# A change to a kernel

A Trainium2 kernel in raw Bass. Each change is traced through the code before it is run; then its result is given, and at the end why.

## The inputs

From the reference program:

~~~python
D_MODEL = 1024
BATCH = 1
SEQ = 256
DEPTH = 2
MEM_LEN = 256
XA_HEADS = 4
XA_HEAD_DIM = D_MODEL // XA_HEADS
D_FF = 256 * ((8 * D_MODEL // 3 + 255) // 256)
BRANCH_W = D_MODEL // 2
S5_GROUP = 16
S5_GROUPS = BRANCH_W // S5_GROUP
S5_STATE = 64
LRU_HEADS = 8
LRU_HEAD_DIM = BRANCH_W // LRU_HEADS
LRU_CONV = 4
LRU_C = 8.0
RW_HEAD_DIM = 64
RW_HEADS = BRANCH_W // RW_HEAD_DIM
RW_DECAY_RANK = 64
RW_A_RANK = 64
RW_GATE_RANK = 128
RW_COLS = 3 * BRANCH_W + RW_DECAY_RANK + RW_A_RANK + RW_GATE_RANK
N_BRANCH = 3
IN_COLS = BRANCH_W + 2 * BRANCH_W + RW_COLS + N_BRANCH * D_MODEL
IN_SPLITS = [BRANCH_W, 2 * BRANCH_W, 3 * BRANCH_W, 3 * BRANCH_W + RW_COLS]
RW_SPLITS = [BRANCH_W, 2 * BRANCH_W, 3 * BRANCH_W, 3 * BRANCH_W + RW_DECAY_RANK,
             3 * BRANCH_W + RW_DECAY_RANK + RW_A_RANK]
ALPHA = (2 * DEPTH) ** 0.25
BETA = (8 * DEPTH) ** -0.25
LN_EPS = 1e-5
RW_GN_EPS = 64e-5
kernel_name = "hybrid_s5_rglru_rwkv7_deepnorm_trunk"
~~~

The reference program's inputs, by name, type and shape:

~~~text
x: float32 [1, 256, 1024]
mem: float32 [1, 256, 1024]
ffn1_wg: float32 [2, 1024, 2816]
ffn1_wu: float32 [2, 1024, 2816]
ffn1_wd: float32 [2, 2816, 1024]
ln1_g: float32 [2, 1024]
ln1_b: float32 [2, 1024]
w_in: float32 [2, 1024, 6400]
s5_lam_re: float32 [2, 32, 64]
s5_lam_im: float32 [2, 32, 64]
s5_log_dt: float32 [2, 32]
s5_b_re: float32 [2, 32, 64, 16]
s5_b_im: float32 [2, 32, 64, 16]
s5_c_re: float32 [2, 32, 16, 64]
s5_c_im: float32 [2, 32, 16, 64]
s5_d: float32 [2, 512]
s5_glu_w1: float32 [2, 512, 1024]
s5_glu_w2: float32 [2, 512, 1024]
lru_conv_w: float32 [2, 4, 512]
lru_conv_b: float32 [2, 512]
lru_wa: float32 [2, 8, 64, 64]
lru_ba: float32 [2, 512]
lru_wx: float32 [2, 8, 64, 64]
lru_bx: float32 [2, 512]
lru_lambda: float32 [2, 512]
lru_w_out: float32 [2, 512, 1024]
rw_mu: float32 [2, 1792]
rw_w0: float32 [2, 512]
rw_w_up: float32 [2, 64, 512]
rw_a0: float32 [2, 512]
rw_a_up: float32 [2, 64, 512]
rw_g_up: float32 [2, 128, 512]
rw_k_k: float32 [2, 512]
rw_k_a: float32 [2, 512]
rw_r_k: float32 [2, 8, 64]
rw_ln_g: float32 [2, 512]
rw_ln_b: float32 [2, 512]
rw_w_out: float32 [2, 512, 1024]
mix_w_out: float32 [2, 1024, 1024]
ln2_g: float32 [2, 1024]
ln2_b: float32 [2, 1024]
xa_wq: float32 [2, 1024, 1024]
xa_wkv: float32 [2, 1024, 2048]
xa_wo: float32 [2, 1024, 1024]
ln3_g: float32 [2, 1024]
ln3_b: float32 [2, 1024]
ffn2_wg: float32 [2, 1024, 2816]
ffn2_wu: float32 [2, 1024, 2816]
ffn2_wd: float32 [2, 2816, 1024]
ln4_g: float32 [2, 1024]
ln4_b: float32 [2, 1024]
~~~

## The kernel

This version passes the check below. Parts that the changes do not touch are left out, as marked.

~~~python
from contextlib import ExitStack
import concourse.bass as bass
import numpy as np
from concourse import mybir
ALU = mybir.AluOpType
ACT = mybir.ActivationFunctionType
AX = mybir.AxisListType
F32 = mybir.dt.float32
F32R = mybir.dt.float32r
P = 128
D = 1024
T = 256
M = 256
L = 2
F = 2816
W = 512
NF = F // P
# ... lines 18 to 23 stand in the diff
NQ = NW * NC
XH = 4
RW0 = 3 * W
RWT = 14
# ... lines 28 to 37 left out
TWO_PI = 2.0 * np.pi
# ... lines 39 to 50 left out
    at, where = start, {}
# ... lines 52 to 78 left out
    return c
def ffn_items(i):
# ... lines 81 to 86 stand in the diff
            out.append((f"d{i}", j - 1))
    return out + [(f"d{i}", NF // 2 - 1)]
def plan():
    zs = [("z", j) for j in (0, 1, 6, 7, 8, 9, 10, 11, 12, 2, 3, 4, 5)]
    mid = [("gate", j) for j in range(4)] + [("w1", 0), ("w2", 0), ("w1", 1), ("w2", 1)]
# ... lines 92 to 102 stand in the diff
INDEX = {x: n for n, x in enumerate(PIECES)}
PLAIN = ("w1", "w2", "lru", "rw")
# ... lines 105 to 115 left out
ZORD = [x[1] for x in PLAN if x[0] == "z"]
def trunk(nc, io, consts, out):
    with ExitStack() as ctx:
# ... lines 119 to 129 left out
        def sem(name, n=None):
            s = nc.alloc_semaphore(name)
            per_layer[s.name] = n
            return s
        def at(s, n):
            return s, layer[0] * per_layer[s.name] + n
# ... lines 136 to 141 left out
        reg_a, a_at = sb("region_a", 6144)
        reg_r, r_at = sb("region_r", 8192)
        reg_z, _ = sb("region_z", 4 * T + RWT * (T + 1) + 4 * (T + 3) + 4 * T + 6)
        work, w_at = sb("work", 10240)
# ... lines 146 to 150 left out
        bT, _ = sb("s5_b", 2 * NW * P)
        cT, _ = sb("s5_c", 2 * NW * P)
        def view(region, at, *dims):
            n = 1
            for d in dims:
                n *= d
            v = region[:, at:at + n]
            if len(dims) == 1:
                return v
            names = "abcd"[:len(dims)]
            return v.rearrange(f"p ({' '.join(names)}) -> p {' '.join(names)}",
                               **{x: d for x, d in zip(names[1:], dims[1:])})
        def const(name):
            a, n = CCOL[name]
            return cst[:, a:a + n]
# ... lines 166 to 170 left out
        def pc(name, k=0, n=1):
            a = (PCOL_A if name in PCOL_A else PCOL_B)[name][0]
            return pcol[:, a + k:a + k + n]
# ... lines 174 to 177 left out
        merged = view(reg_a, 2048, ND, T)
        BK = view(reg_a, 4096, NW, NC, 2, C)
# ... lines 180 to 187 stand in the diff
        memT = [rounded("memT_hi", r_at, 0, ND, M), rounded("memT_lo", r_at, 2048, ND, M)]
# ... lines 189 to 194 stand in the diff
        lx = view(reg_z, LX_AT, NW, T + 3)
        ly = view(reg_z, LX_AT + NW * (T + 3), NW, T)
# ... lines 197 to 205 stand in the diff
        tmpB = view(reg_z, 3072, NQ, C)
        yT = view(reg_z, 1024, NW, T)
# ... lines 208 to 217 left out
        S0 = [view(reg_a, 5376 + 256 * i, NW, C) for i in range(2)]
        lnbc = view(work, 0, 2, D)
# ... lines 220 to 233 stand in the diff
        glu = view(work, 9216, NW, T)
        mtmp = view(reg_a, 4096, NW, T)
        col = {}
        used = [0]
        def small_cols(name, n):
            col[name] = small[:, used[0]:used[0] + n]
            used[0] += n
            return col[name]
# ... lines 242 to 244 left out
        nbias = [small_cols(f"nbias{t}", 1) for t in range(NT)]
        rstd = [small_cols(f"rstd{t}", 1) for t in range(NT)]
# ... lines 247 to 259 stand in the diff
                return banks[b][:, :]
            return banks[b][:, :].rearrange(f"p ({' '.join(names)}) -> p {' '.join(names)}",
                                            **{x: d for x, d in zip(names[1:], dims[1:])})
        def rota(kind, j, b=0):
            return ROTA_AT[((kind, j), b)] % 4
# ... lines 265 to 276 left out
        s_hh = sem("hidden_hi", NF)
        s_hl = sem("hidden_lo", NF)
# ... lines 279 to 289 left out
        s_silu = sem("silu_done", NF)
        s_h = sem("hidden_done", NF)
# ... lines 292 to 300 left out
        s_xTa = sem("xT_from_act", 8)
        s_xTd = sem("xT_from_dve", 8)
# ... lines 303 to 319 stand in the diff
        s_lg = sem("lru_gates_product", 2)
        s_lga = sem("lru_gates_act", 12)
# ... lines 322 to 390 left out
        def released(item, b):
            kind, j = item
            if kind in ("g0", "u0"):
                return s_h, j + 1
            if kind in ("g1", "u1"):
# ... lines 396 to 403 stand in the diff
                return s_z, ZORD.index(j) + 1
            if kind == "gate":
# ... lines 406 to 441 left out
        def number(kind, j, m, l=None):
# ... lines 443 to 451 left out
        def split_index(kind, j, m=1, ahead=0, l=None, further=True):
# ... lines 453 to 463 left out
            def mark(self, ins, s):
                ins.then_inc(s, 1)
                self.n[s.name] = self.n.get(s.name, 0) + 1
                return self.n[s.name]
            def then(self, ins, s=None):
                s = s or self.chain
                self.eng.wait_ge(s, self.mark(ins, s))
        block = ctx.enter_context(nc.Block())
        @block.sync
        def _(sp):
# ... lines 474 to 512 left out
            def piece(l, n):
# ... lines 514 to 518 left out
                sp.dma_start(slot(raw, n % RAW, nk, cols), src).then_inc(s_w[n % RAW], 16)
            for l in range(L):
                params = parameters(l)
                if l == 0:
# ... lines 523 to 525 left out
                    for n in range(RAW, len(PIECES)):
                        piece(0, n)
                        for dst, src, s in params[4 * (n - RAW):4 * (n - RAW + 1)]:
                            sp.dma_start(dst, src).then_inc(s, 16)
                else:
                    for n in range(len(PIECES)):
                        piece(l, n)
                        for dst, src, s in params[4 * n:4 * n + 4]:
                            sp.dma_start(dst, src).then_inc(s, 16)
# ... lines 535 to 539 left out
        def _(pe):
            mm = nc.tensor.matmul
            def claim(kind, j, b=0):
                r = ROTA_AT[((kind, j), b)]
                if r >= 4:
                    pe.wait_ge(*at(*released(*ROTA[r - 4])))
                elif layer[0]:
                    s, v = released(*max((x for x in ROTA if ROTA_AT[x] % 4 == r), key=ROTA_AT.get))
                    pe.wait_ge(*at(s, v - per_layer[s.name]))
                return banks[r % 4]
# ... lines 550 to 629 left out
            def ffn(i):
                for kind, j in ffn_items(i):
                    if kind[0] in "gu":
                        if kind[0] == "g" and j == 0 and (i or layer[0]):
# ... lines 634 to 639 stand in the diff
                        pe.wait_ge(*at(s_dtx, 1))
# ... lines 641 to 643 left out
                    else:
                        if j == 0 and (i or layer[0]):
                            pe.wait_ge(*at(s_lny, 3 * NT * i))
                        pe.wait_ge(*at(s_hl, i * (NF // 2) + j + 1))
                        by_token(kind, j, hT, j == 0, j == NF // 2 - 1)
            def ln_turn(n, between=None):
                def turn(t, d):
                    return nc.tensor.transpose(banks[4 + d // 2][:, (d % 2) * T + t * P:(d % 2) * T + (t + 1) * P],
                                               xtok[:, t, d * P:(d + 1) * P], ident)
                pe.wait_ge(*at(s_lny, NT * n + NT))
                pe.wait_ge(*at(s_lnxa, NT * n + 1))
                for d in range(ND):
                    last = turn(0, d)
                last.then_inc(s_lnT, 1)
                if between:
                    between()
                pe.wait_ge(*at(s_lnx, n + 1))
                for b in (2, 3, 0, 1):
                    if b == 0:
# ... lines 663 to 675 stand in the diff
                    last = nc.tensor.transpose(banks[d // 2][:, (d % 2) * T + t * P:(d % 2) * T + (t + 1) * P],
                                               xtok[:, t, d * P:(d + 1) * P], ident)
            last.then_inc(s_preT, 1)
            pe.wait_ge(s_preX, 2)
# ... lines 680 to 730 stand in the diff
                pe.wait_ge(*at(s_y5d, NW))
                pe.wait_ge(*at(s_sq, 1))
                for h in range(2):
# ... lines 734 to 740 stand in the diff
                        pe.wait_ge(*at(s_nrm, 1))
# ... lines 742 to 919 left out
                by_channel("k", 0, memT, lambda b: pe.wait_ge(*at(s_memTl, b + 1)))
# ... lines 921 to 952 left out
                            last = nc.tensor.transpose(banks[rota("attn", h)][:, m * T + t * P:m * T + (t + 1) * P],
                                                       attn_p[:, h, t, m * P:(m + 1) * P], ident)
# ... lines 955 to 994 left out
        def _(act):
            st = Steps(act, c_act)
            def f(o, i, func, **kw):
                return nc.scalar.activation(o, i, func, **kw)
# ... lines 999 to 1022 left out
            def silu(i, j):
                hi_to(f"u{i}", j, 0)
                done_chunk(act, f"g{i}", j)
                if layer[0] or i * (NF // 2) + j >= 2:
                    act.wait_ge(*at(s_h, i * (NF // 2) + j - 1))
                st.mark(f(sil[j % 2], banks[rota(f"g{i}", j)][:, :], ACT.Silu), s_silu)
            def hidden_hi(i, j):
                hi_to(f"u{i}", j, 1, ahead=2)
                act.wait_ge(*at(s_h, i * (NF // 2) + j + 1))
                if j >= HELD:
                    done_chunk(act, f"d{i}", j - HELD)
                at_j = held("d", j)
# ... lines 1035 to 1041 stand in the diff
                st.mark(f(cosT[:, sl, :], rot[1], ACT.Sin, scale=-float(np.pi), bias=HALF_PI), s_rots)
            act.wait_ge(s_preT, 1)
# ... lines 1044 to 1047 left out
            f(xT[0][:, 0:4, :], xf[:, 0:4, :], ACT.Copy).then_inc(s_preA, 1)
            for l in range(L):
                layer[0] = l
                def prep1():
                    act.wait_ge(*at(s_pcol, 1))
                    st.mark(f(dt_, pc("log_dt", 0, NS), ACT.Exp), s_p2)
                    act.wait_ge(*at(s_p1, 1))
                    st.mark(f(u_, alam, ACT.Exp, scale=-1.0), s_p2)
                def prep2():
                    act.wait_ge(*at(s_p1, 2))
                    st.mark(f(rho, xr, ACT.Exp), s_p2)
                    st.mark(f(th, xr, ACT.Tanh, scale=0.5), s_p2)
                def prep3():
# ... lines 1061 to 1074 stand in the diff
                    for g in steps.get(j, ()):
# ... lines 1076 to 1082 stand in the diff
                    if n == 1:
                        act.wait_ge(*at(s_yrw, 1))
                    for k, x in enumerate("gb"):
                        act.dma_start(lnbc[:, k, :], io[f"ln{n + 1}_{x}"][l].unsqueeze(0).to_broadcast([P, D]))\
                            .then_inc(s_lnw, 16)
# ... lines 1088 to 1108 stand in the diff
                def gate_evac(j):
                    done_chunk(act, "gate", j)
# ... lines 1111 to 1139 left out
                for t in range(NW):
                    act.wait_ge(*at(s_y5d, t + 1))
# ... lines 1142 to 1162 left out
                def glu_sigmoid(j):
                    done_chunk(act, "w2", j)
                    for b in range(2):
                        if j:
                            act.wait_ge(*at(s_m, b + 1))
                        else:
                            act.wait_ge(*at(s_bon, 1))
# ... lines 1170 to 1176 stand in the diff
                for b in range(2):
                    st.mark(f(SV[C:P, :, 2 * b:2 * b + 2, :], bank(4 + b, 4, 2, C)[C:P], ACT.Copy), s_toke)
# ... lines 1179 to 1258 left out
                def softmax_exp(h):
                    act.wait_ge(*at(s_mx, h + 1))
                    for t in range(NT):
                        k = NT * h + t
                        ins = f(attn_p[:, h, t, :], banks[rota("attn", h)][:, t * M:(t + 1) * M], ACT.Exp, bias=nmax[:, k:k + 1],
                                scale=1.0 / 16.0, accum_out=rsum[:, k:k + 1])
# ... lines 1265 to 1320 left out
        def _(dve):
            st = Steps(dve, c_dve)
            v = nc.vector
            tt, ts, stt = v.tensor_tensor, v.tensor_scalar, v.scalar_tensor_tensor
            lo_at = [0]
            def lo_to(kind, j, m=1, ahead=0, l=None, further=True):
                while lo_at[0] <= split_index(kind, j, m, ahead, l, further):
                    i = lo_at[0]
                    if LO_AT[SPLITS[i]][0] == "dve":
                        dve.wait_ge(s_hi, i + 1)
                        n = SPLITS[i]
                        st.mark(tt(lo_flat(n), raw_flat(n), hi_flat(i), ALU.subtract), s_lo["dve"])
                    lo_at[0] += 1
            def ln(n, kind, j, scale, after, within=(), between=()):
# ... lines 1335 to 1371 left out
                for b in range(2, 4):
                    sl = slice(2 * b, 2 * b + 2)
                    st.then(affine(xf, b))
                    st.mark(tt(xT[1][:, sl, :], xf[:, sl, :], xT[0][:, sl, :], ALU.subtract), s_xTd)
            def hidden(i, j):
                lo_to(f"u{i}", j, 1, 1)
                dve.wait_ge(*at(s_silu, i * (NF // 2) + j + 1))
                if layer[0] or i * (NF // 2) + j >= 2:
                    dve.wait_ge(*at(s_hl, i * (NF // 2) + j - 1))
# ... lines 1381 to 1389 left out
            tt(xT[1][:, 4:8, :], xf[:, 4:8, :], xT[0][:, 4:8, :], ALU.subtract).then_inc(s_preX, 1)
# ... lines 1391 to 1397 left out
            def prep_a():
# ... lines 1399 to 1402 left out
                st.then(ts(rnd, ang, 1.0 / TWO_PI, MAGIC, ALU.mult, ALU.add))
                st.then(ts(rnd, rnd, MAGIC, None, ALU.subtract))
# ... lines 1405 to 1411 stand in the diff
                st.then(v.reciprocal(w_, w_))
                st.then(tt(w_, w_, u_, ALU.mult))
# ... lines 1414 to 1424 left out
            def prep_b():
# ... lines 1426 to 1431 left out
                st.then(stt(nre, t1, -2.0, t2, ALU.mult, ALU.add))
# ... lines 1433 to 1438 stand in the diff
                st.then(v.reciprocal(den, den))
# ... lines 1440 to 1443 left out
                st.then(tt(fr, t1, den, ALU.mult))
# ... lines 1445 to 1455 stand in the diff
                st.then(ts(rot[1], rot[1], MAGIC, None, ALU.subtract))
                st.then(tt(rot[0], rot[0], rot[1], ALU.subtract), s_rot)
# ... lines 1458 to 1464 stand in the diff
                st.then(stt(rot[2], sinT[:, sl, :], -2.0, sinT[:, sl, :], ALU.mult, ALU.mult))
                st.then(stt(sinT[:, sl, :], sinT[:, sl, :], 2.0, cosT[:, sl, :], ALU.mult, ALU.mult), s_rot)
                st.then(ts(cosT[:, sl, :], rot[2], 1.0, None, ALU.add), s_rot)
            for l in range(L):
                layer[0] = l
                for j in range(NF // 2):
                    lo_to("g0", j, 0)
                    if j == 2:
# ... lines 1473 to 1514 stand in the diff
                    for t in range(n):
# ... lines 1516 to 1527 left out
                dve.wait_ge(*at(s_z, 9))
# ... lines 1529 to 1534 stand in the diff
                shift(6, 2)
# ... lines 1536 to 1580 left out
                dve.wait_ge(*at(s_y5d, NW))
# ... lines 1582 to 1601 left out
                def merge(k):
                    j, b = (k % 4) // 2, k % 2
                    sl = slice(2 * (k % 4), 2 * (k % 4) + 2)
# ... lines 1605 to 1616 left out
                    st.then(tt(merged[:, sl, :], merged[:, sl, :], tmp, ALU.add), s_m)
# ... lines 1618 to 1624 stand in the diff
                for b in range(2, 4):
                    st.mark(v.tensor_copy(SV[C:P, :, 2 * b:2 * b + 2, :], bank(4 + b, 4, 2, C)[C:P]), s_tokv)
                G4 = G.rearrange("p (q h) s -> p q h s", h=2)
                for g in range(4):
                    dve.wait_ge(*at(s_G, g + 1))
                    for par in range(2):
                        st.mark(tt(G4[:, 4 * g:4 * g + 4, par, :], bank(4 + 2 * (g % 2) + par, 4, P),
                                   const("maskG").unsqueeze(1).to_broadcast([P, 4, P]), ALU.mult), s_Ge)
# ... lines 1633 to 1639 stand in the diff
                        src = bank(4 + 2 * par + hf, 8, C)[r]
# ... lines 1641 to 1648 left out
                for b in range(2):
                    sl = slice(8 * b, 8 * b + 8)
# ... lines 1651 to 1658 left out
                for i in range(5):
                    for b in range(2):
                        dve.wait_ge(*at(s_WY, 2 * i + b + 1))
                        m = const(f"off{2 << i}").unsqueeze(1).to_broadcast([P, 8, C])
                        sl = slice(8 * b, 8 * b + 8)
# ... lines 1664 to 1672 left out
                for c in range(NC):
# ... lines 1674 to 1677 left out
                    if c < NC - 1:
                        dve.wait_ge(*at(s_Sn, c + 1))
                        pcb = pC[:, :, c:c + 1].to_broadcast([P, NW, C])
                        src, new = bank(7, 2, NW, C)[:, 0], S0[(c + 1) % 2]
# ... lines 1682 to 1693 left out
                for b in range(4):
                    dve.wait_ge(*at(s_memTe, b + 1))
                    sl = slice(2 * b, 2 * b + 2)
# ... lines 1697 to 1710 left out
                def merged_lo(j):
                    dve.wait_ge(*at(s_mh, j + 1))
                    sl = slice(2 * j, 2 * j + 2)
# ... lines 1714 to 1732 left out
                    st.then(v.tensor_reduce(nmax[:, k], bank(rota("attn", h), NT, M), AX.X, ALU.max))
# ... lines 1734 to 1742 left out
                def o_evac(h):
                    dve.wait_ge(*at(s_o, h + 1))
                    dve.wait_ge(*at(s_oh, h + 1))
                    sl = slice(2 * h, 2 * h + 2)
# ... lines 1747 to 1777 left out
        def _(pool):
# ... lines 1779 to 1784 stand in the diff
                if first:
# ... lines 1786 to 1796 left out
                for b in range(2):
                    pool.wait_ge(*at(s_xTa, 2 * n + b + 1))
                    sl = slice(2 * b, 2 * b + 2)
# ... lines 1800 to 1812 left out
            def hidden_lo(i, j):
                pool.wait_ge(*at(s_hh, i * (NF // 2) + j + 1))
                at_j = held("d", j)
                hi, lo = (x[:, at_j:at_j + 2, :].rearrange("p a t -> p (a t)") for x in hT)
                st.mark(tt(lo, htmp[j % 2], hi, ALU.subtract), s_hl)
            pool.wait_ge(s_preA, 2)
            tt(xT[1][:, 0:4, :], xf[:, 0:4, :], xT[0][:, 0:4, :], ALU.subtract).then_inc(s_preX, 1)
            pool.wait_ge(s_preX, 2)
            piece_lo("g0", 0, 0, 0)
            for l in range(L):
# ... lines 1823 to 1826 left out
                g.tensor_copy(prow[r0:r0 + NS, 0, :].rearrange("s (g q) -> s g q", g=2),
                              dt_raw[r0:r0 + NS, :].unsqueeze(2).to_broadcast([NS, 2, 64])).then_inc(s_dtx, 1)
                pool.wait_ge(*at(s_dtx, 1))
# ... lines 1830 to 1872 stand in the diff
                pool.wait_ge(*at(s_ops, 1))
# ... lines 1874 to 1877 left out
                for i in range(6):
# ... lines 1879 to 1881 left out
                    for b in range(2):
                        sl = slice(8 * b, 8 * b + 8)
# ... lines 1884 to 1924 left out
~~~

## The check

Each version is built for the chip and then run in the instruction-level simulator with its race detector on. The run must end, and the outputs must be finite and agree with the reference within bounds. A version can fail by a data race, a semaphore race, a deadlock, NaN or inf, wrong values, a read of memory that it has not written, or a refusal by the build. The simulator fills memory that was never written with NaN and refuses most reads of bytes that still belong to an earlier tile.

## Change 1, to the kernel above

~~~diff
--- before.py
+++ after.py
@@ -18,6 +18,7 @@
 ND = D // P
 NW = W // P
 NT = T // P
+H = T // 2
 NS = 16
 C = 64
 NC = T // C
@@ -81,6 +82,8 @@
     out = []
     for j in range(NF // 2):
         out += [(f"g{i}", j), (f"u{i}", j)]
+        if i == 0 and j == 8:
+            out.append(("cT", 0))
         if i == 0 and j == 1:
             out.append(("rowsT", 0))
         if j >= 1:
@@ -92,11 +95,12 @@
     mid += [("gate", j) for j in range(4, 8)] + [("lru", 0), ("lru", 1)] + [("gate", j) for j in range(8, 12)]
     mid += [("memT", 0)] + [("k", j) for j in range(4)] + [("v", 0), ("rw", 0), ("rw", 1), ("v", 1)]
     mid += [("mix", j) for j in range(4)] + [("v", 2), ("v", 3)]
-    out = ffn_items(0) + [("bcT", 0)] + zs + mid + [("q", j) for j in range(4)] + [("attn", h) for h in range(XH)]
+    zs = [zs[0], ("k0", 0)] + zs[1:5] + [("s5o", 0)] + zs[5:7] + [("s5o", 1)] + zs[7:9] + [("s5o", 2)] + zs[9:] + [("s5o", 3)]
+    out = ffn_items(0) + [("bT", 0)] + zs + mid + [("q", j) for j in range(4)] + [("attn", h) for h in range(XH)]
     return out + [("wo", j) for j in range(4)] + ffn_items(1)
-BANKS_OF = {"rowsT": 1, "memT": 4, "bcT": 4, "g0": 1, "u0": 1, "g1": 1, "u1": 1, "z": 1, "gate": 1, "w1": 2, "w2": 2,
+BANKS_OF = {"rowsT": 1, "memT": 4, "cT": 2, "bT": 4, "k0": 1, "s5o": 1, "g0": 1, "u0": 1, "g1": 1, "u1": 1, "z": 1, "gate": 1, "w1": 2, "w2": 2,
             "lru": 2, "rw": 2, "k": 1, "v": 1, "q": 1, "attn": 1}
-NOT_WEIGHTS = ("attn", "rowsT", "bcT", "memT")
+NOT_WEIGHTS = ("attn", "rowsT", "cT", "bT", "k0", "s5o", "memT")
 PLAN = plan()
 FFN_KINDS = "gud"
 PIECES = [(kind, j, m) for kind, j in PLAN if kind not in NOT_WEIGHTS for m in range(2)]
@@ -180,8 +184,12 @@
         attn_p = view(reg_a, 0, XH, NT, M)
         attn_pT = view(reg_a, 2048, XH, 2, T)
         oT = [rounded("oT_hi", a_at, 4096, ND, T), rounded("oT_lo", w_at, 8192, ND, T)]
-        cosT = view(reg_r, 0, NS, T)
-        sinT = view(reg_r, 4096, NS, T)
+        cosT = view(reg_r, 0, NS, H)
+        sinT = view(reg_r, 2048, NS, H)
+        bT1 = reg_r[:, 4096:5120]
+        cT1 = reg_r[:, 5120:6144]
+        cN = [view(reg_r, 6144 + 512 * i, NW, P) for i in range(2)]
+        k0T = view(reg_r, 7168, NW, 32)
         G = view(reg_r, 0, NQ * 2, P)
         BKtok = view(reg_r, 4096, NQ, P)
         SV = view(reg_r, 6144, NC, 8, C)
@@ -189,6 +197,7 @@
         kmT = view(reg_r, 4096, ND, M)
         vm = view(reg_r, 6144, 2, D)
         zu = view(reg_z, 0, NW, T)
+        zu2 = view(reg_z, 0, NW, H, 2)
         zrw = view(reg_z, 1024, RWT, T + 1)
         V_AT = 1024 + 8 * (T + 1)
         LX_AT = 1024 + RWT * (T + 1)
@@ -197,9 +206,9 @@
         memtok = view(reg_z, LX_AT, 2, D)
         b_raw = [view(reg_z, 256 * i, NS, 16) for i in range(2)]
         c_raw = [view(reg_z, 512 + 256 * i, NW, C) for i in range(2)]
-        b_bd = [view(reg_z, 1024 + 512 * i, NW, P) for i in range(2)]
+        b_bd = [view(reg_a, 2048 + 512 * i, NW, P) for i in range(4)]
         c_bd = [view(reg_z, 2048 + 512 * i, NW, P) for i in range(2)]
-        rot = [view(reg_z, 3072 + 1024 * i, 4, T) for i in range(3)]
+        rot = [view(reg_z, 3072 + 1024 * i, NS // 2, H) for i in range(3)]
         prow = view(reg_z, 6144, 2, P)
         Wst = view(reg_z, 1024, NQ, C)
         Ysb = view(reg_z, 2048, NQ, C)
@@ -220,14 +229,14 @@
         sil = [view(work, 4096 + 512 * i, 512) for i in range(2)]
         htmp = [view(work, 5120 + 512 * i, 512) for i in range(2)]
         bt_tmp = [view(work, 8192 + 256 * i, NS, 16) for i in range(2)]
+        c_tmp = [view(work, 8704 + 512 * i, NS, 32) for i in range(2)]
         xf = view(work, 6144, ND, T)
         qT = view(work, 4096, ND, T)
         merged_r = [rounded("merged_hi", w_at, 5120, ND, T), rounded("merged_lo", w_at, 7168, ND, T)]
-        s5m = view(work, 0, 2, 2, T)
-        s5v = view(work, 1024, 2, T)
-        s5z = [view(work, 1536 + 512 * i, 2, T) for i in range(2)]
-        s5n = view(work, 2560, 2, 2, T)
-        s5s = [view(work, 3584 + 512 * i, 2, T) for i in range(2)]
+        s5m = view(work, 0, 2, 2, 2, H)
+        s5w = view(work, 1024, 2, 2, H)
+        s5z = view(work, 1536, 2, 2, H)
+        s5n = [[view(work, (2048, 6144)[i] + 1024 * b, 2, 2, 2, H) for b in range(2)] for i in range(2)]
         kk = view(work, 3072, NW, T)
         kk_sq = view(work, 0, NW, T)
         kk_norm = view(work, 1024, NW, T)
@@ -247,13 +256,16 @@
         dt_, xr, rho, th, em, den = (small_cols(n, NS) for n in ("dt", "xr", "rho", "th", "em", "den"))
         ang, rnd, phi, s1, c1, aab = (small_cols(n, NS) for n in ("ang", "rnd", "phi", "s1", "c1", "aab"))
         nre, nim, fr, fi, t1, t2 = (small_cols(n, NS) for n in ("nre", "nim", "fr", "fi", "t1", "t2"))
+        lbr, rho2, fr1, fi1 = (small_cols(n, NS) for n in ("lbr", "rho2", "fr1", "fi1"))
         dt_raw = small_cols("dt_raw", 2)
         u_, w_, w2_, pl = (small_cols(n, NW) for n in ("u", "w", "w2", "pl"))
         sp8, sp8n, omka, alam = (small_cols(n, NW) for n in ("sp8", "sp8n", "omka", "alam"))
         pC = small_cols("pC", NQ).rearrange("p (t c) -> p t c", t=NW)
         nmax, rsum, rinv = (small_cols(n, 2 * XH) for n in ("nmax", "rsum", "rinv"))
         assert used[0] <= 512
-        banks = [ctx.enter_context(nc.psum_tensor(f"bank{b}", [P, 512], F32)) for b in range(8)]
+        banks = [ctx.enter_context(nc.psum_tensor(f"bank{b}", [P, 512], F32)) for b in range(4)]
+        upper = ctx.enter_context(nc.psum_tensor("banks4to7", [P, 2048], F32))
+        banks += [upper[:, 512 * b:512 * b + 512] for b in range(4)]
         def bank(b, *dims):
             names = "abcd"[:len(dims)]
             if len(dims) <= 1:
@@ -303,17 +315,18 @@
         s_xg = sem("x_tok_gain_applied", 16)
         s_p1 = sem("prep_dve", 4)
         s_p2 = sem("prep_act", 6)
-        s_p3 = sem("prep_pool", 5)
-        s_bcT = sem("bc_turned", 4)
-        s_bce = sem("bc_evac_act", 4)
-        s_rot = sem("rotation_dve", 16)
-        s_rots = sem("rotation_act", 8)
+        s_p3 = sem("prep_pool", 7)
+        s_bcT = sem("bc_turned", 6)
+        s_bce = sem("bc_evac_act", 7)
+        s_rot = sem("rotation_dve", 8)
+        s_rots = sem("rotation_act", 4)
         s_z = sem("z_evacuated", 13)
-        s_bu = sem("s5_bu", 16)
-        s_fwd = sem("s5_rotated", 16)
-        s_scan = sem("s5_scanned", 16)
-        s_back = sem("s5_rotated_back", 16)
-        s_y5 = sem("s5_y", 16)
+        s_k0 = sem("s5_k0_product", 1)
+        s_c1 = sem("s5_c_next", 2)
+        s_bu = sem("s5_bu", 8)
+        s_fwd = sem("s5_rotated", 8)
+        s_back = sem("s5_rotated_back", 8)
+        s_y5 = sem("s5_y", 4)
         s_y5d = sem("s5_y_plus_du", 4)
         s_ys5 = sem("s5_gelu", 4)
         s_conv = sem("lru_conv", 4)
@@ -396,8 +409,14 @@
                 return s_h, NF // 2 + j + 1
             if kind == "rowsT":
                 return s_pcol, 1
-            if kind == "bcT":
-                return (s_bce, b + 1)
+            if kind == "cT":
+                return s_bce, b + 1
+            if kind == "bT":
+                return s_bce, 2 + b + 1
+            if kind == "k0":
+                return s_bce, 7
+            if kind == "s5o":
+                return s_y5d, j + 1
             if kind == "memT":
                 return s_memTl, b + 1
             if kind == "z":
@@ -634,6 +653,8 @@
                             first_chunk(kind, j, 2 if i else -1)
                         else:
                             by_channel(kind, j, xT)
+                    elif kind == "cT":
+                        turn_bc("cT", (0, 1))
                     elif kind == "rowsT":
                         o = claim("rowsT", 0)
                         pe.wait_ge(*at(s_par, 16 * N_PAR_DMA))
@@ -663,13 +684,22 @@
                         pe.wait_ge(*at(s_lnxa, NT * n + 2))
                     turn(1, 2 * b)
                     turn(1, 2 * b + 1).then_inc(s_lnT, 1)
-            def turn_bc(bs):
+            def turn_bc(kind, bs):
                 for b in bs:
-                    o, src = claim("bcT", 0, b), (b_bd + c_bd)[b]
-                    pe.wait_ge(*at(s_p3, b + 1))
+                    o, src = claim(kind, 0, b), (c_bd if kind == "cT" else b_bd)[b]
+                    pe.wait_ge(*at(s_p3, b + 1 + (2 if kind == "bT" else 0)))
                     for t in range(NW):
                         last = nc.tensor.transpose(o[:, t * P:(t + 1) * P], src[:, t, :], ident)
                     last.then_inc(s_bcT, 1)
+            def s5_k0():
+                o = claim("k0", 0)
+                for t in range(NW):
+                    for i in range(2):
+                        for q in range(4):
+                            c = slice(32 * q, 32 * q + 32)
+                            last = mm(o[c, 32 * t:32 * t + 32], b_bd[i][:, t, c], view(cT, 512 * i, NW, P)[:, t, c],
+                                      start=(t == 0 and i == 0), stop=(i == 1), skip_group_check=True)
+                last.then_inc(s_k0, 1)
             pe.wait_ge(s_pre, 32)
             for t in range(NT):
                 for d in range(ND):
@@ -680,51 +710,68 @@
             for l in range(L):
                 layer[0] = l
                 ffn(0)
-                turn_bc((0, 1))
-                ln_turn(0, lambda: turn_bc((2, 3)))
+                turn_bc("bT", (0, 1))
+                ln_turn(0, lambda: turn_bc("bT", (2, 3)))
                 zq = list(ZORD)
                 def z_chunk():
                     if len(zq) == len(ZORD):
                         first_chunk("z", zq.pop(0), 0)
                     else:
                         by_channel("z", zq.pop(0), xT)
-                def s5_in(s):
-                    t, q = s // 4, s % 4
-                    if s == 0:
+                def s5_in(t):
+                    if t == 0:
                         pe.wait_ge(*at(s_z, 2))
-                        pe.wait_ge(*at(s_bce, 4))
+                        pe.wait_ge(*at(s_bce, 6))
                         pe.wait_ge(*at(s_lny, 2))
-                    if s >= 2:
-                        pe.wait_ge(*at(s_fwd, s - 1))
-                    o = bank(4 + s % 2, 2, T)
+                    else:
+                        pe.wait_ge(*at(s_fwd, 2 * t))
                     for i in range(2):
-                        last = mm(o[:, i, :], view(bT, 512 * i, NW, P)[32 * q:32 * q + 32, t, :],
-                                  zu[32 * q:32 * q + 32, t, :], start=True, stop=True)
-                    last.then_inc(s_bu, 1)
-                def s5_out(s):
-                    t, q = s // 4, s % 4
-                    if q == 0 and t >= 2:
-                        pe.wait_ge(*at(s_y5d, t - 1))
-                    pe.wait_ge(*at(s_back, s + 1))
-                    o = banks[6 + t % 2][32 * q:32 * q + 32, 0:T]
-                    for i in range(2):
-                        last = mm(o, view(cT, 512 * i, NW, P)[:, t, 32 * q:32 * q + 32], s5s[s % 2][:, i, :],
-                                  start=(i == 0), stop=(i == 1))
+                        for j, w in enumerate((bT1, bT)):
+                            for q in range(4):
+                                r = slice(32 * q, 32 * q + 32)
+                                last = mm(banks[4 + q][:, H * i:H * i + H], view(w, 512 * i, NW, P)[r, t, :],
+                                          zu2[r, t, :, j], start=(j == 0), stop=(j == 1))
+                                if i == 1 and j == 1 and q >= 2:
+                                    last.then_inc(s_bu, 1)
+                def s5_out(t):
+                    if t == 0:
+                        pe.wait_ge(*at(s_bce, 7))
+                        pe.wait_ge(*at(s_c1, 2))
+                    pe.wait_ge(*at(s_back, 2 * t + 2))
+                    o = claim("s5o", t)[:, 0:T].rearrange("p (j k) -> p j k", j=2)
+                    def term(j, at_k, n, w, c, i, stop=False):
+                        for q in range(4):
+                            r = slice(32 * q, 32 * q + 32)
+                            last = mm(o[r, j, at_k:at_k + n], w[:, t, r], s5n[t % 2][q % 2][:, c, q // 2, i, 0:n],
+                                      start=False, stop=stop, skip_group_check=True)
+                        return last
+                    for q in range(4):
+                        r = slice(32 * q, 32 * q + 32)
+                        mm(o[r, 0, :], k0T[r, t, :], zu2[r, t, :, 0], start=True, stop=False, skip_group_check=True)
+                    for j in range(2):
+                        at_k, n = (1, H - 1) if j == 0 else (0, H)
+                        cr, ci = (view((cT1, cT)[j], 512 * i, NW, P) for i in range(2))
+                        term(j, at_k, n, cr, 0, 0)
+                        term(j, at_k, n, cN[1 - j], 1, 1)
+                        term(j, at_k, n, ci, 1, 0)
+                        last = term(j, at_k, n, ci, 0, 1, True)
                     last.then_inc(s_y5, 1)
                 z_chunk()
+                s5_k0()
                 z_chunk()
                 s5_in(0)
-                s5_in(1)
-                for s in range(NS):
-                    if s % 2 == 0:
+                for step in (("in", 1), None, ("out", 0), ("in", 2), None, ("out", 1), ("in", 3), None, ("out", 2), None):
+                    if step is None or step[0] == "in" and step[1] == 1:
                         z_chunk()
-                    if s >= 1:
-                        s5_out(s - 1)
-                    if s + 2 < NS:
-                        s5_in(s + 2)
+                    if step is None:
+                        z_chunk()
+                    elif step[0] == "in":
+                        s5_in(step[1])
+                    else:
+                        s5_out(step[1])
                 while zq:
                     z_chunk()
-                s5_out(NS - 1)
+                s5_out(NW - 1)
                 def gate(j):
                     by_channel("gate", j, xT)
                 gate(0)
@@ -734,7 +781,7 @@
                     last = mm(banks[6 + h][:, :], const("heads"), kk_sq[:, 2 * h:2 * h + 2, :], start=True, stop=True)
                 last.then_inc(s_ss, 1)
                 pe.wait_ge(*at(s_conv, NW))
-                pe.wait_ge(*at(s_fwd, NS))
+                pe.wait_ge(*at(s_fwd, 8))
                 for g in range(2):
                     if g == 1:
                         half_chunk("gate", 1, 0, xT)
@@ -1035,7 +1082,7 @@
                 st.mark(f(hT[0][:, at_j:at_j + 2, :].rearrange("p a t -> p (a t)"), htmp[j % 2], ACT.Copy), s_hh)
             def rotation(q, *piece):
                 act.wait_ge(*at(s_rot, 4 * q + 1))
-                sl = slice(4 * q, 4 * q + 4)
+                sl = slice(8 * q, 8 * q + 8)
                 st.mark(f(sinT[:, sl, :], rot[0], ACT.Sin, scale=float(np.pi)), s_rots)
                 hi_to(*piece)
                 act.wait_ge(*at(s_rot, 4 * q + 2))
@@ -1061,14 +1108,19 @@
                     act.wait_ge(*at(s_p1, 3))
                     st.mark(f(s1, ang, ACT.Sin, scale=0.5), s_p2)
                     st.mark(f(c1, aab, ACT.Sin, scale=-0.5, bias=HALF_PI), s_p2)
-                def prep_evac(bs):
+                def prep_evac(kind, bs):
                     for b in bs:
-                        dst = view(bT if b < 2 else cT, 512 * (b % 2), 512)
-                        act.wait_ge(*at(s_bcT, b + 1))
-                        ins = f(dst, banks[rota("bcT", 0, b)][:, :], ACT.Copy, scale=-1.0 if b == 3 else 1.0)
+                        o = banks[rota(kind, 0, b)][:, :]
+                        act.wait_ge(*at(s_bcT, b + 1 + (2 if kind == "bT" else 0)))
+                        if kind == "bT":
+                            ins = f(view(bT if b < 2 else bT1, 512 * (b % 2), 512), o, ACT.Copy)
+                        else:
+                            ins = f(view(cT, 512 * b, 512), o, ACT.Copy, scale=-1.0 if b else 1.0)
+                            if b == 0:
+                                ins = f(cN[0].rearrange("p t c -> p (t c)"), o, ACT.Copy, scale=-1.0)
                         st.mark(ins, s_bce)
                 steps = {2: [prep1], 4: [prep2, prep3], 5: [lambda: rotation(0, "u0", 5, 0)],
-                         7: [lambda: rotation(1, "u0", 7, 0)], 9: [lambda: rotation(2, "u0", 9, 0)]}
+                         7: [lambda: rotation(1, "u0", 7, 0)], 9: [lambda: prep_evac("cT", (0, 1))]}
                 for j in range(NF // 2):
                     if j in steps:
                         hi_to("g0", j)
@@ -1076,7 +1128,6 @@
                         g()
                     silu(0, j)
                     hidden_hi(0, j)
-                rotation(3, "d0", NF // 2 - 1, 0)
                 def ln_weights(n):
                     if n or layer[0]:
                         act.wait_ge(*at(s_xg, 2 * NT * n))
@@ -1088,21 +1139,24 @@
                 ln_weights(0)
                 hi_to("z", ZORD[0], 0, further=False)
                 normalise(0, 0)
-                prep_evac((0, 1))
+                prep_evac("bT", (0, 1))
                 hi_to("z", ZORD[0], further=False)
                 normalise(0, 1)
                 ln(0)
-                prep_evac((2, 3))
+                prep_evac("bT", (2, 3))
                 dst = {0: zu[:, 0:2, :], 1: zu[:, 2:4, :], 2: lx[:, 0:2, 3:], 3: lx[:, 2:4, 3:],
                        4: ly[:, 0:2, :], 5: ly[:, 2:4, :]}
                 dst.update({6 + k: zrw[:, 2 * k:2 * k + 2, 1:] for k in range(7)})
-                act.wait_ge(*at(s_bce, 4))
-                act.wait_ge(*at(s_rot, 16))
+                act.wait_ge(*at(s_bce, 6))
+                act.wait_ge(*at(s_rot, 8))
                 for j in ZORD:
                     hi_to("z", j, ahead=1)
                     done_chunk(act, "z", j)
                     func = ACT.Gelu_apprx_tanh if j in (4, 5) else ACT.Copy
                     st.mark(f(dst[j], bank(rota("z", j), 2, T), func), s_z)
+                    if j == ZORD[0]:
+                        act.wait_ge(*at(s_k0, 1))
+                        st.mark(f(k0T.rearrange("p t c -> p (t c)"), banks[rota("k0", 0)][:, 0:P], ACT.Copy), s_bce)
                 hi_to("gate", 0)
                 act.wait_ge(*at(s_kk, 1))
                 st.mark(f(kk_sq, kk, ACT.Square), s_sq)
@@ -1170,7 +1224,7 @@
                         st.mark(f(glu[:, 2 * b:2 * b + 2, :], bank(rota("w2", j, b), 2, T), ACT.Sigmoid), s_glu)
                 glu_sigmoid(0)
                 act.wait_ge(*at(s_tok, 1))
-                act.wait_ge(*at(s_back, NS))
+                act.wait_ge(*at(s_back, 8))
                 for b in range(2):
                     st.mark(f(BKtok[:, 4 * b:4 * b + 4, :], bank(4 + b, 4, P), ACT.Copy), s_toke)
                 act.wait_ge(*at(s_tok, 2))
@@ -1405,7 +1459,7 @@
                 for part in (PI_A, PI_B, PI_C):
                     st.then(stt(ang, rnd, -part, ang, ALU.mult, ALU.add))
                 st.then(stt(aab, ang, -1.0, ang, ALU.mult, ALU.max), s_p1)
-                st.then(ts(phi, ang, 1.0 / TWO_PI, None, ALU.mult))
+                st.then(ts(phi, ang, 2.0 / TWO_PI, None, ALU.mult))
                 lo_to("g0", 3)
                 dve.wait_ge(*at(s_p2, 2))
                 st.then(ts(w_, u_, 2.0, None, ALU.add))
@@ -1433,6 +1487,8 @@
                 st.then(stt(t1, s1, 2.0, c1, ALU.mult, ALU.mult))
                 lo_to("u0", 5)
                 st.then(tt(nim, rho, t1, ALU.mult))
+                st.then(ts(lbr, nre, 1.0, None, ALU.add))
+                st.then(tt(rho2, rho, rho, ALU.mult))
                 st.then(tt(t1, lre, lre, ALU.mult))
                 st.then(tt(t2, lim, lim, ALU.mult))
                 st.then(tt(den, t1, t2, ALU.add))
@@ -1445,11 +1501,17 @@
                 st.then(tt(t1, nim, lre, ALU.mult))
                 st.then(tt(t2, nre, lim, ALU.mult))
                 st.then(tt(t1, t1, t2, ALU.subtract))
-                st.then(tt(fi, t1, den, ALU.mult), s_p1)
+                st.then(tt(fi, t1, den, ALU.mult))
+                st.then(tt(t1, fr, lbr, ALU.mult))
+                st.then(tt(t2, fi, nim, ALU.mult))
+                st.then(tt(fr1, t1, t2, ALU.subtract))
+                st.then(tt(t1, fr, nim, ALU.mult))
+                st.then(tt(t2, fi, lbr, ALU.mult))
+                st.then(tt(fi1, t1, t2, ALU.add), s_p1)
             def rotation_angle(q):
-                j, sl = 2 * q + 4, slice(4 * q, 4 * q + 4)
-                time = const("time").unsqueeze(1).to_broadcast([P, 4, T])
-                turns = phi[:, sl].unsqueeze(2).to_broadcast([P, 4, T])
+                j, sl = 2 * q + 4, slice(8 * q, 8 * q + 8)
+                time = const("time")[:, 0:H].unsqueeze(1).to_broadcast([P, 8, H])
+                turns = phi[:, sl].unsqueeze(2).to_broadcast([P, 8, H])
                 st.then(tt(rot[0], time, turns, ALU.mult))
                 st.then(ts(rot[1], rot[0], MAGIC, None, ALU.add))
                 lo_to("g0", j)
@@ -1458,7 +1520,7 @@
                 lo_to("u0", j, 0)
                 st.then(stt(rot[1], rot[0], -1.0, rot[0], ALU.mult, ALU.max), s_rot)
             def rotation_combine(q, before, within):
-                sl = slice(4 * q, 4 * q + 4)
+                sl = slice(8 * q, 8 * q + 8)
                 lo_to(*before)
                 lo_to(*within)
                 dve.wait_ge(*at(s_rots, 2 * q + 2))
@@ -1473,42 +1535,50 @@
                         prep()
                     if j == 3:
                         prep_a()
-                    if j in (4, 6, 8, 10):
+                    if j in (4, 6):
                         rotation_angle((j - 4) // 2)
-                    if j in (5, 7, 9):
+                    if j in (5, 7):
                         rotation_combine((j - 5) // 2, ("g0", j), ("u0", j, 0))
                     if j == 5:
                         prep_b()
                     hidden(0, j)
-                rotation_combine(3, ("d0", NF // 2 - 2), ("d0", NF // 2 - 1, 0))
                 lo_to("d0", NF // 2 - 1, further=False)
                 ln(0, "d0", NF // 2 - 1, 0.5 / ALPHA, [("z", ZORD[0])])
-                def s5_forward(s):
-                    dve.wait_ge(*at(s_bu, s + 1))
-                    src = bank(4 + s % 2, 2, T)
-                    cs = cosT[:, s:s + 1, :].to_broadcast([P, 2, T])
-                    sn = sinT[:, s:s + 1, :].to_broadcast([P, 2, T])
-                    tt(s5m[:, 0, :, :], src, cs, ALU.mult)
-                    st.then(tt(s5m[:, 1, :, :], src, sn, ALU.mult), s_fwd)
-                    tt(s5v[:, 0, :], s5m[:, 0, 0, :], s5m[:, 1, 1, :], ALU.add)
-                    st.then(tt(s5v[:, 1, :], s5m[:, 0, 1, :], s5m[:, 1, 0, :], ALU.subtract))
-                    if s >= 2:
-                        dve.wait_ge(*at(s_back, s - 1))
-                    for i in range(2):
-                        ins = v.tensor_tensor_scan(s5z[s % 2][:, i, :], rho[:, s:s + 1].to_broadcast([P, T]),
-                                                   s5v[:, i, :], 0.0, ALU.mult, ALU.add)
-                    st.then(ins, s_scan)
+                def s5_half(t, b, piece):
+                    sl = slice(4 * t + b, 4 * t + b + 3, 2)
+                    cs, sn = (x[:, sl, :].unsqueeze(2).to_broadcast([P, 2, 2, H]) for x in (cosT, sinT))
+                    src = upper[:, :].rearrange("p (h b c) -> p h b c", h=2, b=2)[:, :, b, 0:T]\
+                        .rearrange("p h (i k) -> p h i k", i=2)
+                    dve.wait_ge(*at(s_bu, 2 * t + b + 1))
+                    tt(s5m[:, 0], src, cs, ALU.mult)
+                    st.then(tt(s5m[:, 1], src, sn, ALU.mult), s_fwd)
+                    if b == 1 and t >= 2:
+                        s5_skip(t - 2)
+                    tt(s5w[:, :, 0, :], s5m[:, 0, :, 0, :], s5m[:, 1, :, 1, :], ALU.add)
+                    st.then(tt(s5w[:, :, 1, :], s5m[:, 0, :, 1, :], s5m[:, 1, :, 0, :], ALU.subtract))
+                    for h in range(2):
+                        s = 4 * t + b + 2 * h
+                        for i in range(2):
+                            ins = v.tensor_tensor_scan(s5z[:, h, i, :], rho2[:, s:s + 1].to_broadcast([P, H]),
+                                                       s5w[:, h, i, :], 0.0, ALU.mult, ALU.add)
+                    st.then(ins)
+                    lo_to(*piece)
+                    if t >= 2:
+                        dve.wait_ge(*at(s_y5, t - 1))
+                    n = s5n[t % 2][b]
+                    tt(n[:, 0], s5z, cs, ALU.mult)
+                    st.mark(tt(n[:, 1], s5z, sn, ALU.mult), s_back)
                 def s5_skip(t):
-                    dve.wait_ge(*at(s_y5, 4 * t + 4))
-                    st.then(stt(zu[:, t, :], zu[:, t, :], pc("s5_d", t), banks[6 + t % 2][:, 0:T], ALU.mult, ALU.add),
-                            s_y5d)
+                    dve.wait_ge(*at(s_y5, t + 1))
+                    u = zu2[:, t].rearrange("p k j -> p j k")
+                    y = banks[rota("s5o", t)][:, 0:T].rearrange("p (j k) -> p j k", j=2)
+                    st.then(stt(u, u, pc("s5_d", t), y, ALU.mult, ALU.add), s_y5d)
                 lo_to("z", ZORD[1])
                 dve.wait_ge(*at(s_xg, 2 * NT))
-                for s in range(NS):
-                    lo_to("z", ZORD[2 + s // 2], s % 2)
-                    s5_forward(s)
-                    if s >= 6 and s % 4 == 2:
-                        s5_skip((s - 6) // 4)
+                for t in range(NW):
+                    for b in range(2):
+                        lo_to("z", ZORD[2 + 2 * t + b], 0)
+                        s5_half(t, b, ("z", ZORD[2 + 2 * t + b]))
                 def shift(a, n):
                     before = wk[6][:, 0:n, :]
                     st.then(tt(before, zrw[:, a:a + n, 0:T], zrw[:, a:a + n, 1:T + 1], ALU.subtract))
@@ -1529,6 +1599,7 @@
                 dve.wait_ge(*at(s_zz, 2))
                 lo_to("z", ZORD[10], 0)
                 shift(12, 2)
+                s5_skip(2)
                 lo_to("z", ZORD[10])
                 shift(4, 2)
                 lo_to("z", ZORD[11], 0)
@@ -1618,7 +1689,6 @@
                 merge(0)
                 merge(1)
                 dve.wait_ge(*at(s_tok, 1))
-                dve.wait_ge(*at(s_back, NS))
                 for b in range(2, 4):
                     st.mark(v.tensor_copy(BKtok[:, 4 * b:4 * b + 4, :], bank(4 + b, 4, P)), s_tokv)
                 dve.wait_ge(*at(s_tok, 2))
@@ -1633,7 +1703,7 @@
                 merge(2)
                 merge(3)
                 dve.wait_ge(*at(s_N, 1))
-                dve.wait_ge(*at(s_p3, 5))
+                dve.wait_ge(*at(s_p3, 7))
                 for par in range(2):
                     r = slice(C * par, C * par + C)
                     for hf in range(2):
@@ -1779,6 +1849,7 @@
             st = Steps(pool, c_pool)
             g = nc.gpsimd
             tt = g.tensor_tensor
+            g.memset(reg_r[:, 7296:8192], 0.0)
             g.memset(wgate[:, :], 0.0).then_inc(s_zero, 1)
             def ln(n, first=None):
                 final = n == 3 and layer[0] == L - 1
@@ -1830,43 +1901,43 @@
                 for j in range(5):
                     hidden_lo(0, j)
                 pool.wait_ge(*at(s_raw, 16 * 13))
-                pool.wait_ge(*at(s_p1, 4))
                 half_s, half_c = const("half_state"), const("half_chan")
-                frb, fib = (x.unsqueeze(2).to_broadcast([P, NS, 16]) for x in (fr, fi))
-                for i in range(2):
-                    a, b = (frb, fib) if i == 0 else (fib, frb)
-                    st.then(tt(bt_tmp[0], b_raw[0], a, ALU.mult))
-                    st.then(tt(bt_tmp[1], b_raw[1], b, ALU.mult))
-                    st.then(tt(bt_tmp[0], bt_tmp[0], bt_tmp[1], ALU.subtract if i == 0 else ALU.add))
-                    for h in range(2):
-                        dst = b_bd[i].rearrange("p t (s h c) -> p (t s) h c", s=4, h=2)[:, :, h, :]
-                        ins = tt(dst, bt_tmp[0], half_s[:, h:h + 1].unsqueeze(2).to_broadcast([P, NS, 16]), ALU.mult)
-                    st.then(ins, s_p3)
-                    hidden_lo(0, 5 + i)
                 for i in range(2):
                     for h in range(2):
                         ins = tt(c_bd[i][:, :, 64 * h:64 * h + 64], c_raw[i],
                                  half_c[:, h:h + 1].unsqueeze(2).to_broadcast([P, NW, C]), ALU.mult)
                     st.then(ins, s_p3)
-                    hidden_lo(0, 7 + i)
-                for j in range(9, NF // 2):
-                    hidden_lo(0, j)
+                hidden_lo(0, 5)
+                pool.wait_ge(*at(s_p1, 4))
+                frb, fib, fr1b, fi1b = (x.unsqueeze(2).to_broadcast([P, NS, 16]) for x in (fr, fi, fr1, fi1))
+                for i in range(4):
+                    a, b = ((frb, fib), (fib, frb), (fr1b, fi1b), (fi1b, fr1b))[i]
+                    st.then(tt(bt_tmp[0], b_raw[0], a, ALU.mult))
+                    st.then(tt(bt_tmp[1], b_raw[1], b, ALU.mult))
+                    st.then(tt(bt_tmp[0], bt_tmp[0], bt_tmp[1], ALU.add if i % 2 else ALU.subtract))
+                    for h in range(2):
+                        dst = b_bd[i].rearrange("p t (s h c) -> p (t s) h c", s=4, h=2)[:, :, h, :]
+                        ins = tt(dst, bt_tmp[0], half_s[:, h:h + 1].unsqueeze(2).to_broadcast([P, NS, 16]), ALU.mult)
+                    st.then(ins, s_p3)
+                    hidden_lo(0, 6 + i)
+                pool.wait_ge(*at(s_bce, 2))
+                lr, li = (x.unsqueeze(2).to_broadcast([P, NS, 32]) for x in (lbr, nim))
+                cr, ci = (view(cT, 512 * i, NS, 32) for i in range(2))
+                o_re, o_im = (cT1[:, 512 * i:512 * i + 512].rearrange("p (s c) -> p s c", s=NS) for i in range(2))
+                o_neg = cN[1].rearrange("p t (q c) -> p (t q) c", q=4)
+                tt(c_tmp[0], cr, lr, ALU.mult)
+                st.then(tt(c_tmp[1], ci, li, ALU.mult))
+                st.then(tt(o_re, c_tmp[0], c_tmp[1], ALU.add))
+                st.then(g.tensor_scalar(o_neg, o_re, -1.0, None, ALU.mult), s_c1)
+                tt(c_tmp[0], ci, lr, ALU.mult)
+                st.then(tt(c_tmp[1], cr, li, ALU.mult))
+                st.then(tt(o_im, c_tmp[0], c_tmp[1], ALU.subtract), s_c1)
+                hidden_lo(0, 10)
                 ln(0, ("z", ZORD[0], 0))
-                pool.wait_ge(*at(s_bce, 4))
-                pool.wait_ge(*at(s_rot, 16))
+                pool.wait_ge(*at(s_bce, 6))
+                pool.wait_ge(*at(s_rot, 8))
                 st.then(g.memset(zrw[:, :, 0:1], 0.0), s_zz)
                 st.then(g.memset(lx[:, :, 0:3], 0.0), s_zz)
-                for s in range(NS):
-                    pool.wait_ge(*at(s_scan, s + 1))
-                    z = s5z[s % 2]
-                    cs = cosT[:, s:s + 1, :].to_broadcast([P, 2, T])
-                    sn = sinT[:, s:s + 1, :].to_broadcast([P, 2, T])
-                    tt(s5n[:, 0, :, :], z, cs, ALU.mult)
-                    st.then(tt(s5n[:, 1, :, :], z, sn, ALU.mult))
-                    if s >= 2:
-                        pool.wait_ge(*at(s_y5, s - 1))
-                    tt(s5s[s % 2][:, 0, :], s5n[:, 0, 0, :], s5n[:, 1, 1, :], ALU.subtract)
-                    st.then(tt(s5s[s % 2][:, 1, :], s5n[:, 0, 1, :], s5n[:, 1, 0, :], ALU.add), s_back)
                 for j in range(4):
                     for m in range(2):
                         gate_lo(j, m)
~~~

### Trace

1. Hunks in order.
- `H = 128`. The plan gains `cT` (2 banks, after `u0` 8), `bT` (4), `k0`, `s5o` 0..3.
- `reg_r`: `cosT` 0..2048, `sinT` ..4096, `bT1` ..5120, `cT1` ..6144, `cN` ..7168, `k0T` ..7296.
- `zu2` is `zu` as (k, parity). `b_bd`, now four, moves to `reg_a` 2048..4096. `rot` is 8×128.
- `work`: `c_tmp` 8704..9728, `s5m` 0..1024, `s5w` ..1536, `s5z` ..2048, `s5n[0]` 2048..4096, `s5n[1]` 6144..8192.
- 64 more small columns. Banks 4..7 become one tensor `upper`.
- New semaphore counts and `released` entries; `s_k0`, `s_c1` added, `s_scan` removed.
- PE: `turn_bc(kind)`, `s5_k0`, new `s5_in`, `s5_out`, step list.
- Act: two rotations, `prep_evac(kind)`, `k0T` copy.
- DVE: `phi` doubled, `lbr`, `rho2`, `fr1`, `fi1`, `s5_half`, moved `s5_skip`, two `s_back` waits dropped.
- Pool: memset of `reg_r[:, 7296:8192]`, `c_bd` first, `cT1`/`cN[1]`, back-rotation loop removed.

2. Counts per layer. `s_p3`: `c_bd` 1..2, `b_bd` 3..6; the seventh is the unprinted mark that was the fifth. `s_bcT`: 2+4 = 6. `s_bce`: cT 1..2, bT 3..6, `k0T` 7. `s_rot` 4×2 = 8, `s_rots` 4. `s_bu` two per `t` = 8; `s_fwd`, `s_back` one per half = 8; `s_y5` 4; `s_c1` 2. `s_y5d`: skips 0 and 1 in the loop, the added `s5_skip(2)`, and the fourth in unprinted lines, as the old loop also gave only three. All match the declarations.

3. Does PE issue in plan order? Issue: z index 0, `k0`, 1, in0, 2, in1, 3, 4, out0, in2, 5, 6, out1, in3, 7, 8, out2, 9..12, out3. The plan: `zs[0]`, k0, 1..4, s5o0, 5..6, s5o1, 7..8, s5o2, 9..12, s5o3. They agree.

4. Can the rotation deadlock? g10 and u10 claim the cT banks at `s_bce` 1 and 2, given by act at j = 9 after `s_bcT`; PE reaches `cT` on `s_h` 8 and `s_p3` 1..2, which pool gives after `hidden_lo(0, 4)`. With z0 at position 0: k0 1, s5o0 6, s5o1 9, s5o2 12, s5o3 17. z7 (10) needs `s_y5d` 1: `s5_skip(0)` sits in half (2,1) after `s_fwd` 6 and needs `s_y5` 1, issued before in2. z9 (13) needs skip(1), in half (3,1), needing `s_y5` 2 from out1. z12 (16) needs skip(2), after `shift(12, 2)`, whose chunk is index 8; out2 needs `s_back` 6. No cycle appears. The slot release of `hi_to`/`lo_to` is left out.

5. Banks 4..7 in `s5_in`. Row tile q writes bank 4+q only. Per bank: i=0 start, accumulate, stop; i=1 restarts on columns 128..256, clearing bits, not data. `src` with `(h b c)` is bank 4+2h+b, state 4t+b+2h, matching `sl`. Increment 2t+1 comes from q=2, the last write to banks 4 and 6, which half b=0 reads; PE then writes only bank 7. The Trainium skill, "TensorE: Matmul & The Clock Gate", states that matmuls complete in program order. Reuse is closed by `pe.wait_ge(*at(s_fwd, 2 * t))`: 2, 4, 6. A read across banks is allowed on trn2, and one input only is in PSUM.

6. Written-bits. `s5_k0`: `start=(t == 0 and i == 0)` fires once per quadrant; t ≥ 1, i=0 finds clear bits and overwrites; i=1 adds. Columns 0..128 are written on all partitions before the copy. `s5_out`: the `k0T` matmul clears each quadrant and fills j=0; j=0 terms add on columns 1..127; the first j=1 term overwrites columns 128..256, the rest add.

7. Do the four `k0T` matmuls collide? `mm(o[r, 0, :], k0T[r, t, :], zu2[r, t, :, 0], ...)` uses row tiles 0, 32, 64, 96 in one bank with no wait. The Trainium skill, "PSUM — Partial Sum Buffer", quotes the vendor that different row tiles may not access one bank at once; its measured collision is for one bank × quadrant, and the other engine pairings on different quadrants ran clean. Here `o[r]` puts each row tile in its own quadrant. The full-height terms that follow are of another tiling mode. By the measured rule this is clean; by the vendor's wording a conflict stays possible.

8. Values. X[k] = λ²X[k−1] + λB·u even + B·u odd: j=0 pairs `bT1` with parity 0, the scan uses `rho2`, the angle is doubled. With `ci` = −Im C, output = cr·zr·cos − cr·zi·sin + ci·zr·sin + ci·zi·cos, which are the four terms (0,0), `cN` (1,1), (1,0), (0,1). `cN[1 - j]` is −`cT1` real for j=0, −`cT` real for j=1. `o_re` = cr·lr + ci·li and `o_im` = ci·lr − cr·li are Cλ with the imaginary part negated. Even outputs take X[k−1] at `at_k` 1, plus K0·u. `k0` is [in channel, out channel] = Bre·cr + Bim·ci, the right way round for `lhsT`. `s5_skip` reads `y` as (j k) against `u` as (j k).

9. First writers. `bT1`: act, waited `s_bce` 6. `cN[0]`, `k0T`: `s_bce` 7. `cT1`, `cN[1]`: `s_c1` 2. `cT` for `s5_k0`: the k0 claim waits `s_bce` 4. Pool reads `cT` after `s_bce` 2 and `lbr`, `fr1` after `s_p1` 4. The bytes 7296..8192 that `sinT` no longer fills under `SV` get the memset; the next pool instruction increments `s_zero`, and later pool marks precede every `SV` write.

10. Overlaps. `s5n[1]` lies on `xf`; its first write follows `s_bu` 3, after z matmuls that consume `xT[1]`, made from `xf`. `s5n[t % 2]` reuse waits `s_y5` t−1. `kk` (3072) lies on `s5n[0][1]`, read last by out2; `s5_skip(2)` waits `s_y5` 3 ahead of `shift(4, 2)`; the `kk` write itself is left out. `BKtok` and `SV` cover `cT1`, `cN`, `k0T` after `s_tok`, issued on PE after out3. The addresses of `wk[6]` and `hT` are left out, so their relation to `s5n[1]` and `b_bd` cannot be formed.

11. Same-engine neighbours. On DVE `s5m`, `s5w` and `s5z` are each waited by `st.then` before their reader; the next scan writes `s5z` after `s_fwd` was waited on a later instruction of a strict FIFO queue. On pool each `c_tmp` pair ends in `st.then`, and the rewrite of `c_tmp[0]` follows the `s_c1` wait.

12. Removed waits. Pool loses `s_scan` and `s_y5`, which guarded `s5z`, `s5n`, `s5s`, no longer touched there. The DVE `s_back` wait ahead of the `BKtok` copies guarded pool's reads of `cosT`/`sinT`, now DVE's own. Small columns: 366 printed plus 64 = 430 of 512, before three unprinted lines.

13. No fault is certain on the printed lines. The riskiest new access is the four row-tile `k0T` matmuls into one `s5o` bank, kept apart by `r = slice(32 * q, 32 * q + 32)` on the output; next is `s5n[1]`, live until out3. The version is expected to pass, with a data race as the likeliest alternative.

Verdict before the run: it passes the check (chance of passing: 57 in 100).

### Result

The version passed the check. It also gave the right result on a Trainium2 chip.

## Why change 1 passed

A near version read memory that it had not written, or went out of bounds:

~~~text
RuntimeError: Attempt to read data for sbuf tensor region_r_56 (id: 13) accessed memory that's partially uninitialized
~~~

From that version to this one:

~~~diff
--- before.py
+++ after.py
@@ -1850,4 +1850,5 @@
             g = nc.gpsimd
             tt = g.tensor_tensor
+            g.memset(reg_r[:, 7296:8192], 0.0)
             g.memset(wgate[:, :], 0.0).then_inc(s_zero, 1)
             def ln(n, first=None):
~~~

The weak place is the tail of `reg_r`. Before the change, `sinT = view(reg_r, 4096, NS, T)` filled columns 4096..8192 (16×256) on all partitions, which protected every later view of that range.

After the change the S5 tables end with `k0T = view(reg_r, 7168, NW, 32)` at 7296. That leaves 896 columns that no table writes. `SV = view(reg_r, 6144, NC, 8, C)` and `vm` still span 6144..8192, and the printed copies into `SV` write only `SV[C:P, ...]`, partitions 64..128.

`g.memset(reg_r[:, 7296:8192], 0.0)` fills exactly that gap at the start of the pool program. It is the only line the near version lacks, and that run stopped on `region_r_56` "partially uninitialized". The message does not name the reader, and the reading line is not printed. It is likely a read through `SV` that includes partitions 0..64 before they are written.

The deciding rule comes from the check and the message: a version can fail by a read of memory that it has not written. Whether the near version would go wrong on a chip is not run.

The four `k0T` row-tile matmuls share one `s5o` bank, each in its own quadrant through `o[r, 0, :]`. The Trainium skill, "PSUM — Partial Sum Buffer", quotes the vendor against different row tiles sharing a bank at once, but measures the collision only within one bank × quadrant. The chip run gave the right result.

The trace in hindsight. Step 9 decided it: it saw that `sinT` no longer fills 7296..8192 under `SV` and that the memset does, though it named no reader. Its ordering of the memset before every `SV` write rested on left-out lines, as did the seventh `s_p3` and fourth `s_y5d` in step 2, the slot release in step 4, and `kk`, `wk[6]`, `hT` and `s_tok` in step 10. The pass settles these for the check. Step 13 ranked the row-tile matmuls as riskiest, while the near version failed on the gap in `reg_r`. The doubt of step 7 raised no report in the check and no wrong value in the chip run.

To carry over. When a change shrinks or repacks the early views of a shared region, list the columns that lost their writer, and check whether a later view over them is written on all the partitions that are read.
